# A change to a kernel

A Trainium2 kernel in Tile. Each change is traced through the code before it is run; then its result is given, and at the end why.

## The inputs

From the reference program:

~~~python
D_MODEL = 1024
BATCH = 1
SEQ = 256
DEPTH = 2
D_FF = 2816
FFN_RES_SCALE = 0.5
RMS_EPS = 1e-6
PLE_DIM = 256
QBLK = 128
A_HEADS = 8
A_KV_HEADS = 2
A_GROUP = A_HEADS // A_KV_HEADS
A_HEAD_DIM = 64
WINDOW = 128
B_HEADS = 8
B_Q_LORA = 256
B_KV_LORA = 128
B_NOPE_DIM = 64
B_ROPE_DIM = 32
B_V_DIM = 64
ROPE_THETA = 10000.0
C_HEADS = 16
C_HEAD_DIM = 64
FORGET_BIAS_CENTER = 3.0
N_EVEN = (DEPTH + 1) // 2
N_ODD = DEPTH // 2
EVEN_IN_SPLITS = (A_HEADS * A_HEAD_DIM, A_KV_HEADS * A_HEAD_DIM, A_KV_HEADS * A_HEAD_DIM, B_Q_LORA, B_KV_LORA, B_ROPE_DIM)
EVEN_IN_DIM = A_HEADS * A_HEAD_DIM + 2 * A_KV_HEADS * A_HEAD_DIM + B_Q_LORA + B_KV_LORA + B_ROPE_DIM
EVEN_MIX_DIM = A_HEADS * A_HEAD_DIM + B_HEADS * B_V_DIM
ODD_MIX_DIM = C_HEADS * C_HEAD_DIM
ODD_IN_DIM = 3 * ODD_MIX_DIM + C_HEADS
DEPTH_2 = 1
N_MEM = 256
EPS = 1e-6
NEG = -1e30
MOBA_HEADS = 8
MOBA_HD = 64
MOBA_WIDTH = MOBA_HEADS * MOBA_HD
MOBA_BLOCK = 256
MOBA_TOPK = 3
Q_CHUNK = 128
GMLP_GROUPS = 8
def setup_inputs(seed=0):
    out = dict(first_inputs(seed))
    for name, value in second_inputs(seed + 1).items():
        if name != "x":
            out[name + "_2"] = value
    return out
def setup_inputs(seed=0):
    import zlib
    import numpy as np
    out = dict(_drawn_inputs(seed))
    spreads = {}
    factors = {'ple_norm': 2.811,
     'ev_sinks': 3.7,
     'ev_cq_norm': 4.412,
     'ev_ckv_norm': 3.123,
     'norm_mix_g_2': 4.866,
     'gmlp_norm_g_2': 8.0,
     'norm_xa_g_2': 8.0,
     'norm_mem_g_2': 8.0,
     'norm_ffn_g_2': 30.88,
     'final_g_2': 31.968}
    for name, (base, spread) in spreads.items():
        noise = np.random.default_rng([zlib.crc32(name.encode()), seed]).standard_normal(out[name].shape)
        drawn = base * np.exp(spread * noise) if base else spread * noise
        out[name] = __import__('jax').numpy.asarray(drawn.astype(out[name].dtype))
    for name, factor in factors.items():
        out[name] = (out[name] * factor).astype(out[name].dtype)
    return out
~~~

## The kernel

This version passes the check below. Parts that the changes do not touch are left out, as marked.

~~~python
import numpy as np
import concourse.bass as bass
import concourse.tile as tile
from concourse import mybir
F = mybir.dt.float32
R = mybir.dt.float32r
I32 = mybir.dt.int32
U32 = mybir.dt.uint32
AF = mybir.ActivationFunctionType
OP = mybir.AluOpType
AX = mybir.AxisListType
D = 1024
S = 256
FF = 2816
NCH = FF // 256
EPS = 1e-6
NEG = -1e30
PIECE = 1024
NHL = 7
NRAW = 4
LAG = 5.2
# ... lines 22 to 28 stand in the diff
         "ffa_norm1", "mix_norm1", "ffb_norm1", "ple_norm1",
         "norm_mix_g_2", "norm_xa_g_2", "norm_mem_g_2", "norm_ffn_g_2"]
class Unit:
    __slots__ = ("blocks", "cost", "fn", "piece", "views")
    def __init__(self, fn, cost, blocks=()):
        self.fn, self.cost, self.blocks = fn, cost, list(blocks)
        self.piece = None
def cut(x, w):
    return x.rearrange("p (a b) -> p a b", b=w)
def gap(cost):
    return Unit(None, cost)
class Body:
    def __init__(self, tc, ap):
        self.tc, self.nc, self.ap = tc, tc.nc, ap
        self.ev, self.od, self.xa, self.m2, self.pe = {}, {}, {}, {}, {}
    def sb(self, shape, dt, tag, bufs=1):
        return self.pool.tile(shape, dt, name=tag, tag=tag, bufs=bufs)
    def slot(self, tag, bufs, n, dt=F):
        return self.sb([128, n], dt, tag, bufs)
    def short(self, dt=F):
        return self.slot("s", 10, 512, dt)
    def ps(self, shape, tag):
        bufs = 2 if tag[0] == "a" else 1
        full = self.psum.tile([128, 512], F, name=tag, tag=tag, bufs=bufs)
        n = int(np.prod(shape[1:]))
        v = full[:shape[0], :n]
        if len(shape) == 3:
            v = v.rearrange("p (a b) -> p a b", a=shape[1])
        elif len(shape) == 4:
            v = v.rearrange("p (a b c) -> p a b c", a=shape[1], b=shape[2])
        return v
    def mm3(self, out, xh, xl, wh, wl, start, stop):
        t = self.nc.tensor
        t.matmul(out, xh, wh, start=start, stop=False)
        t.matmul(out, xh, wl, start=False, stop=False)
        t.matmul(out, xl, wh, start=False, stop=stop)
    def lin(self, t, key, nk, cols, getx, tag, done, group=None):
        w = sum(c[1] for c in cols)
        per = group or max(1, PIECE // w)
        st = {}
        for k0 in range(0, nk, per):
            ks = list(range(k0, min(nk, k0 + per)))
            def fn(wv, ks=ks):
                if ks[0] == 0:
                    st["ps"] = self.ps([128, w], tag)
                for (wh, wl), k in zip(wv, ks):
                    xh, xl = getx(k)
                    self.mm3(st["ps"], xh, xl, wh, wl, k == 0, k == nk - 1)
                if ks[-1] == nk - 1:
                    done(st["ps"])
            yield Unit(fn, 3 * w * len(ks) / 2400.0, [(key, k, tuple(cols)) for k in ks])
    def lin2(self, t, key, nk, getx, tags, done, last_split=True):
        st = {}
        n = nk - 2 if last_split else nk
        for k in range(n):
            def fn(wv, k=k):
                if k == 0:
                    st[0], st[1] = self.ps([128, 512], tags[0]), self.ps([128, 512], tags[1])
                xh, xl = getx(k)
                for hf in range(2):
                    self.mm3(st[hf], xh, xl, wv[hf][0], wv[hf][1], k == 0, k == nk - 1)
                if k == nk - 1:
                    done(0, st[0])
                    done(1, st[1])
# ... lines 93 to 96 left out
            def fn(wv, hf=hf):
                if nk == 2:
                    st[hf] = self.ps([128, 512], tags[hf])
                for i, k in enumerate((nk - 2, nk - 1)):
                    xh, xl = getx(k)
                    self.mm3(st[hf], xh, xl, wv[i][0], wv[i][1], k == 0, k == nk - 1)
                done(hf, st[hf])
# ... lines 104 to 116 left out
    def split_T(self, src, n, dh, dl, tag, gain=None, scale=None):
# ... lines 118 to 121 left out
        if gain is None:
            if scale is None:
                nc.scalar.activation(dh, tp, AF.Copy)
                nc.vector.tensor_tensor(dl, tp, dh.bitcast(F), op=OP.subtract)
            else:
                nc.scalar.activation(dh, tp, AF.Copy, scale=scale)
                nc.vector.scalar_tensor_tensor(dl, tp, scale, dh.bitcast(F), op0=OP.mult, op1=OP.subtract)
        else:
            for j in range(n):
                nc.scalar.activation(dh[:, j, :], tp[:, j, :], AF.Copy, scale=gain[:, j:j + 1])
# ... lines 132 to 146 left out
            def fn(_):
                if hf == 0:
                    (newx or self.new_x)(t)
                s = self.h[t] if src is None else src(t)
                self.split_T(s[:, 512 * hf:512 * hf + 512], 4, self.xH[t][:, 4 * hf:4 * hf + 4, :],
                             self.xL[t][:, 4 * hf:4 * hf + 4, :], f"{'pm'[hf]}{t}",
                             gain=self.gcols[:, gi + 4 * hf:gi + 4 * hf + 4])
                if hf == 1:
                    ss = self.sumsq(s, 1024)
                    self.rs[t] = self.sb([128, 1], F, f"{rname}{t}", 2)
                    self.rsqrt(ss, 1024, self.rs[t])
# ... lines 158 to 162 left out
    def ffn(self, t, key, normname):
# ... lines 164 to 168 left out
        def gu(c):
# ... lines 170 to 175 left out
            return list(self.lin(t, key + "gu", 8, [(256 * c, 256), (FF + 256 * c, 256)], self.getx(t), f"m{t}", done))
# ... lines 177 to 183 left out
                def fn(wv, i=i):
                    if c == 0 and i == 0:
                        acc[0], acc[1] = self.ps([128, 512], f"a{t}"), self.ps([128, 512], f"a{t}")
                    if last and i == 0:
                        tr(c)
                    h, l = aT[c]
                    for j in range(2):
                        k, hf = (j, i) if last else (i, j)
                        self.mm3(acc[hf], h[:, k, :], l[:, k, :], wv[j][0], wv[j][1],
                                 c == 0 and k == 0, last and k == 1)
                    if last:
                        hs = self.h[t][:, 512 * i:512 * i + 512]
                        nc.vector.scalar_tensor_tensor(hs, acc[i], 0.5, hs, op0=OP.mult, op1=OP.add)
# ... lines 197 to 205 left out
                def fn(wv, f0=f0, c=c):
                    tr(c - 1)
                    f0(wv)
# ... lines 209 to 213 left out
    def ple(self, t, i):
        nc = self.nc
        pp = {}
        def load(_):
# ... lines 218 to 221 left out
            nc.scalar.activation(pp["H"], raw, AF.Copy)
# ... lines 223 to 226 left out
        ns = list(self.norm(t, f"ple_norm{i}"))
# ... lines 228 to 243 left out
    def attn(self, t, nh, nk, qk, v, hd, out, scale, mask=None, sink=None, cq=None, ptags=("p", "m")):
# ... lines 245 to 250 left out
            def fn(_):
                hb = G if nk == 1 else 2
                s = [cut(self.short(), 256) for _ in range(2)]
                sm = self.sb([128, 6, G], F, "sm", 4)
                mx, neg, den = sm[:, 0], sm[:, 1], sm[:, 2]
                for b in range(0, G, hb):
                    ps = self.ps([128, hb, K], f"a{t}")
                    for j in range(hb):
                        q, ks = qk(g * G + b + j)
                        for c, kk in enumerate(ks):
                            nc.tensor.matmul(ps[:, j, 128 * c:128 * c + 128], q, kk, start=True, stop=True)
                    for j in range(hb):
                        m, o, i = mask(g * G + b + j), s[(b + j) // 2][:, (b + j) % 2, :K], ps[:, j, :]
                        if m is None:
                            m = self.mask[:, :128].unsqueeze(1).to_broadcast([128, nk, 128])
                            o, i = cut(o, 128), cut(i, 128)
                        nc.vector.tensor_tensor_reduce(
                            out=o, in0=i, in1=m, op0=OP.add, op1=OP.max, scale=scale, scalar=-3e38,
                            accum_out=mx[:, b + j:b + j + 1])
                if sink is not None:
                    nc.vector.tensor_tensor(mx, mx, sink(g), op=OP.max)
                if cq is not None:
                    nc.vector.tensor_tensor(sm[:, 3], mx, cq(g), op=OP.add)
                    nc.vector.tensor_tensor(neg, cq(g), sm[:, 3], op=OP.subtract)
                else:
                    nc.vector.tensor_scalar(neg, mx, -1.0, None, op0=OP.mult)
                for j in range(G):
                    e = s[j // 2][:, j % 2, :K]
                    nc.scalar.activation(e, e, AF.Exp, bias=neg[:, j:j + 1], accum_out=den[:, j:j + 1])
                if sink is not None:
                    nc.gpsimd.tensor_tensor(sm[:, 3], sink(g), mx, op=OP.subtract)
                    nc.scalar.activation(sm[:, 4], sm[:, 3], AF.Exp)
                    nc.gpsimd.tensor_tensor(den, den, sm[:, 4], op=OP.add)
                nc.vector.reciprocal(sm[:, 5], den)
                st[g] = (s, sm)
            return Unit(fn, 1.7 if nk == 2 else 1.7)
        def trans(g):
            def fn(_):
                s, sm = st[g]
                hb = 4 // nk
                pT = []
                for i, b in enumerate(range(0, G, hb)):
                    tp = self.ps([128, hb, nk, 128], f"{ptags[i % len(ptags)]}{t}")
                    for j in range(hb):
                        for c in range(nk):
                            nc.tensor.transpose(tp[:, j, c, :], s[(b + j) // 2][:, (b + j) % 2, 128 * c:128 * c + 128],
                                                self.ident)
                    p = self.sb([128, 512], F, "pTs", 4).rearrange("p (a b c) -> p a b c", a=hb, b=nk)
                    if i % 2:
                        nc.vector.tensor_copy(p, tp)
                    else:
                        nc.scalar.activation(p, tp, AF.Copy)
                    pT.append(p)
                st[g] = (pT, sm)
            return Unit(fn, 1.0)
        def pv(g):
            def fn(_):
                pT, sm = st.pop(g)
                hb = 4 // nk
                po = self.ps([128, G, hd], f"{ptags[0]}{t}")
                for j in range(G):
                    vs = v(g * G + j)
                    for c in range(nk):
                        nc.tensor.matmul(po[:, j, :], pT[j // hb][:, j % hb, c, :], vs[c], start=c == 0, stop=c == nk - 1)
                nc.vector.tensor_tensor(out(g), po, sm[:, 5].unsqueeze(2).to_broadcast([128, G, hd]), op=OP.mult)
# ... lines 316 to 329 left out
        sb = cs[:, 1].unsqueeze(1).to_broadcast([128, nh, half])
# ... lines 331 to 335 left out
    def heads_T(self, src, w, n, dst, tag):
# ... lines 337 to 340 left out
        nc.scalar.activation(dst, tp[:w], AF.Copy)
# ... lines 342 to 346 left out
    def even(self, t):
        nc = self.nc
        yield from self.norm(t, "mix_norm0")
        V = self.ev.setdefault(t, {})
        def e0(ps):
            V["kt"] = self.slot("KT", 2, 2048)
# ... lines 353 to 364 left out
            nc.scalar.activation(V["e0"], ps, AF.Copy, scale=self.rs[t])
# ... lines 366 to 372 left out
        def e1(ps):
            nc.scalar.activation(V["ak"], ps[:, :128], AF.Copy, scale=self.rs[t])
            nc.scalar.activation(V["av"], ps[:, 128:], AF.Copy, scale=self.rs[t])
        def e2(ps):
            nc.scalar.activation(V["aq"], ps, AF.Copy, scale=self.rs[t])
# ... lines 378 to 383 left out
        us = list(self.lin(t, "ev_in", 8, [(672, 512)], self.getx(t), f"m{t}", e2))
# ... lines 385 to 391 left out
        def uq0(ps):
            nc.scalar.activation(V["qcat"][:, :, :64], ps.rearrange("p (h d) -> p h d", h=8), AF.Copy, scale=V["rq"])
        def uq1(ps):
            qr = V["qr"]
            nc.scalar.activation(qr, ps, AF.Copy, scale=V["rq"])
# ... lines 397 to 400 left out
        def kv(hf, ps):
            if hf == 0:
                nc.scalar.activation(V["kcat"][:, :, :64], ps.rearrange("p (h d) -> p h d", h=8), AF.Copy,
                                     scale=V["rkv"])
            else:
                nc.scalar.activation(V["v"], ps, AF.Copy, scale=V["rkv"])
# ... lines 407 to 412 left out
        a = list(self.attn(
# ... lines 414 to 417 left out
            def fn(_):
                if nm == "qcat":
                    V["qcatT", hf] = cut(self.short(), 128)
                    d = V["qcatT", hf]
                else:
                    d = V["kcatT"][:, 4 * hf:4 * hf + 4, :]
                self.heads_T(V[nm][:, 4 * hf:4 * hf + 4, :], 96, 4, d[:96], f"p{t}")
# ... lines 425 to 433 left out
            def fn(_):
                if hf == 0:
                    self.new_x(t)
                self.split_T(O()[:, 512 * hf:512 * hf + 512], 4, self.xH[t][:, 4 * hf:4 * hf + 4, :],
                             self.xL[t][:, 4 * hf:4 * hf + 4, :], f"m{t}")
            return Unit(fn, 0.5)
        b = list(self.attn(
# ... lines 441 to 456 left out
    def odd(self, t):
        nc = self.nc
        yield from self.norm(t, "mix_norm1")
        V = self.od.setdefault(t, {})
# ... lines 461 to 468 left out
        fu = list(self.lin(t, "od_in", 8, [(3072, 16)], self.getx(t), f"p{t}", fdone, group=8))
        yield from fu
        def cat(nm, hf, w):
            def done(ps):
# ... lines 473 to 476 left out
                nc.scalar.activation(V[nm][:, 8 * hf:8 * hf + 8, :64], ps.rearrange("p (h d) -> p h d", h=8), AF.Copy,
                                     scale=self.rs[t])
            return done
        def vdone(hf):
            def done(ps):
                if hf == 0:
                    V["v"] = self.slot("V", 2, 1024)
                nc.scalar.activation(V["v"][:, 512 * hf:512 * hf + 512], ps, AF.Copy, scale=self.rs[t])
# ... lines 485 to 495 left out
        def catT(nm, g):
            def fn(_):
                if nm == "q":
                    V["qT", g] = cut(self.slot("qT", 4, 512), 128)
                    d = V["qT", g]
                else:
                    if g == 0:
                        V["kT"] = cut(self.slot("KT", 2, 2048), 128)
                    d = V["kT"][:, 4 * g:4 * g + 4, :]
                self.heads_T(V[nm][:, 4 * g:4 * g + 4, :], 65, 4, d[:65], f"p{t}")
# ... lines 506 to 509 left out
        us = list(self.lin(t, "od_in", 8, [(0, 512)], self.getx(t), f"m{t}", cat("q", 0, 65)))
        us += list(self.lin(t, "od_in", 8, [(512, 512)], self.getx(t), f"m{t}", cat("q", 1, 65)))
# ... lines 512 to 515 left out
        us = list(self.lin(t, "od_in", 8, [(2048, 512)], self.getx(t), f"m{t}", vdone(0)))
        us += list(self.lin(t, "od_in", 8, [(2560, 512)], self.getx(t), f"m{t}", vdone(1)))
# ... lines 518 to 522 left out
        b = list(self.attn(
# ... lines 524 to 528 left out
            def fn(_):
                if hf == 0:
                    self.new_x(t)
                self.split_T(O()[:, 512 * hf:512 * hf + 512], 4, self.xH[t][:, 4 * hf:4 * hf + 4, :],
                             self.xL[t][:, 4 * hf:4 * hf + 4, :], f"m{t}")
# ... lines 534 to 545 left out
    def memkv(self, t):
        nc = self.nc
        V = self.xa.setdefault(t, {})
# ... lines 549 to 559 left out
            def fn(_):
                self.split_T(V["mem"][:, 512 * hf:512 * hf + 512], 4, *V["m"][hf], f"p{t}",
                             gain=self.gcols[:, gi + 4 * hf:gi + 4 * hf + 4])
            return fn
        def kdone(ps):
            V["kn"] = cut(self.sb([128, 512], F, "rope", 2), 128)
            nc.scalar.activation(V["kn"].rearrange("p a b -> p (a b)"), ps, AF.Copy, scale=V["rm"])
        def vdone(ps):
            nc.scalar.activation(V["v"], ps, AF.Copy, scale=V["rm"])
# ... lines 569 to 572 left out
        us = list(self.lin(t, "xa_kv", 8, [(512, 512)], x, f"m{t}", vdone))
        return ([Unit(load, 0.0)], [Unit(half(0), 0.5), Unit(half(1), 0.5)],
                list(self.lin(t, "xa_kv", 8, [(0, 512)], x, f"m{t}", kdone)), us[:1] + [Unit(kT, 0.5)] + us[1:])
    def fin1(self, t):
        nc = self.nc
        def fn(_):
            fin_g = self.slot("E", 2, 1024)
            self.row(fin_g, "final_norm", 1024)
            ss = self.sumsq(self.h[t], 1024)
            r = self.sb([128, 1], F, "rf", 2)
            self.rsqrt(ss, 1024, r)
            for hf in range(2):
                hs = self.h[t][:, 512 * hf:512 * hf + 512]
                nc.vector.scalar_tensor_tensor(hs, hs, r, fin_g[:, 512 * hf:512 * hf + 512], op0=OP.mult, op1=OP.mult)
        yield Unit(fn, 0.0)
    def mix2(self, t):
        nc = self.nc
        V = self.m2.setdefault(t, {})
        yield from self.norm(t, "norm_mix_g_2")
        x = self.getx(t)
        def qk(nm):
            def done(ps):
                if nm == "k":
                    V["c1"], V["c2"] = self.slot("C1", 2, 1040), self.slot("C2", 2, 1040)
                    V["kt"], V["vs"] = self.slot("KT", 2, 2048), self.slot("V", 2, 1024)
# ... lines 598 to 603 left out
                nc.scalar.activation(raw, ps, AF.Copy, scale=self.rs[t])
# ... lines 605 to 609 left out
            def fn(_):
                self.heads_T(V[nm].rearrange("p (n w) -> p n w", n=4), 128, 4, V[nm + "T"], f"p{t}")
            return Unit(fn, 0.5)
        def vdone(ps):
            nc.scalar.activation(V["v"], ps, AF.Copy, scale=self.rs[t])
# ... lines 615 to 632 left out
        a = list(self.attn(
# ... lines 634 to 636 left out
        gv = list(self.lin(t, "in2", 8, [(2048, 512)], x, f"m{t}", gelu("v_")))
# ... lines 638 to 664 left out
        for nm, c0 in (("ga", 2560), ("gb", 3584)):
            for hf in range(2):
                us += list(self.lin(t, "in2", 8, [(c0 + 512 * hf, 512)], x, f"m{t}", gate(nm, hf)))
# ... lines 668 to 684 left out
            def fn(_):
                if hf == 0:
                    self.new_x(t)
                self.split_T(V["ga"][:, 512 * hf:512 * hf + 512], 4, self.xH[t][:, 4 * hf:4 * hf + 4, :],
                             self.xL[t][:, 4 * hf:4 * hf + 4, :], f"{'pm'[hf]}{t}", scale=0.5)
# ... lines 690 to 694 left out
        us = list(self.lin2(t, "out2", 8, self.getx(t), (f"a{t}", f"a{t}"), self.residual(t)))
        yield us[0]
        yield from mload
        yield from us[1:5]
        yield from mT
        yield from us[5:]
        yield self.mark(t, "mix2")
        yield from self.cross(t, mk, mv)
    def cross(self, t, mk, mv):
        nc = self.nc
        V = self.xa[t]
        ns = list(self.norm(t, "norm_xa_g_2"))
        yield from mk
        yield from ns[1:3]
        yield from mv
        def qdone(ps):
            w = self.slot("E", 2, 1024)
            V["q"], V["qT"] = cut(w[:, :512], 128), cut(w[:, 512:], 128)
            nc.scalar.activation(V["q"].rearrange("p a b -> p (a b)"), ps, AF.Copy, scale=self.rs[t])
        yield from self.lin(t, "xa_q", 8, [(0, 512)], self.getx(t), f"m{t}", qdone)
        yield gap(0.7)
        def qT(_):
            self.heads_T(V["q"], 128, 4, V["qT"], f"p{t}")
        yield Unit(qT, 0.5)
        yield gap(0.7)
        O = self.sb_later(V, "out", [128, 1024], "ao", 2)
        a = list(self.attn(
            t, 4, 2, lambda h: (V["qT"][:, h, :], [self.xa[c]["kT"][:, h, :] for c in range(2)]),
            lambda h: [self.xa[c]["v"][:, 128 * h:128 * h + 128] for c in range(2)],
            128, lambda g: cut(O()[:, :512], 128), 128.0 ** -0.5, mask=lambda h: None))
        yield a[0]
        yield gap(3.0)
        yield a[1]
        yield gap(1.0)
        yield a[2]
        yield gap(1.0)
        def oT(_):
            self.new_x(t)
            self.split_T(O()[:, :512], 4, self.xH[t][:, :4], self.xL[t][:, :4], f"p{t}")
        yield Unit(oT, 0.5)
        yield gap(1.0)
        yield from self.lin2(t, "xa_o", 4, self.getx(t), (f"a{t}", f"a{t}"), self.residual(t))
    def units(self, t):
        for i in range(2):
            yield from self.ffn(t, f"ffa{i}", f"ffa_norm{i}")
            yield self.mark(t, f"ffa{i}")
            yield from (self.even(t) if i == 0 else self.odd(t))
            yield self.mark(t, f"mix{i}")
            yield from self.ffn(t, f"ffb{i}", f"ffb_norm{i}")
            if i == 0 and t == 1:
                yield Unit(self.stage2, 0.0)
            yield self.mark(t, f"ffb{i}")
            yield from self.ple(t, i)
            yield self.mark(t, f"ple{i}")
        yield from self.fin1(t)
        yield self.mark(t, "fin1")
        yield from self.mix2(t)
        yield self.mark(t, "xa")
# ... lines 753 to 760 stand in the diff
        pass
    def weights(self, units):
        self.pieces = []
        cur = 0
        for u in units[0]:
            if not u.blocks:
                continue
            w = sum(sum(c[1] for c in b[2]) for b in u.blocks)
            assert w <= PIECE
            if not self.pieces or cur + w > PIECE:
                self.pieces.append([])
                cur = 0
            u.piece = (len(self.pieces) - 1, cur)
            self.pieces[-1] += u.blocks
            cur += w
        it = iter([u for u in units[0] if u.blocks])
        for u in units[1]:
            if u.blocks:
                o = next(it)
                assert o.blocks == u.blocks
                u.piece = o.piece
        self.widths = [sum(sum(c[1] for c in b[2]) for b in p) for p in self.pieces]
        self.offs = np.concatenate([[0], np.cumsum([128 * w for w in self.widths])]).tolist()
        self.items = []
        for j in range(128 + DAHEAD):
            if j >= DAHEAD:
                self.items.append(("U", j - DAHEAD))
            if j < 128:
                self.items.append(("D", j))
        n = len(self.pieces)
        self.slots = [p % NHL for p in range(n)] + [m % NP for m in range(len(self.items))]
        last = {}
        self.prev = []
        for p, sl in enumerate(self.slots):
            self.prev.append(last.get(sl, -1))
            last[sl] = p
    def pack(self, get):
        out = np.empty(self.offs[-1], np.float32)
        for p, off, n in zip(self.pieces, self.offs, self.widths):
            v = out[off:off + 128 * n].reshape(128, n)
            c = 0
            for key, k, cols in p:
                for c0, w in cols:
                    v[:, c:c + w] = get(key)[128 * k:128 * k + 128, c0:c0 + w]
                    c += w
        return out
    def load_piece(self, p):
        n = len(self.pieces)
        if p < n:
            w, off = self.widths[p], self.offs[p]
            src = self.ap["ws"][off:off + 128 * w].rearrange("(p w) -> p w", w=w)
        else:
            w = PIECE
            kind, j = self.items[p - n]
            src = self.ap["wdn"][j] if kind == "D" else self.ap["wup"][:, j, :]
        raw = self.sb([128, PIECE], F, "raw", NRAW)[:, :w]
        self.nc.sync.dma_start(raw, src)
        self.raw[p] = raw
    def split(self, p):
        nc = self.nc
        while self.next_load < len(self.slots) and self.next_load < p + NRAW:
            self.load_piece(self.next_load)
            self.next_load += 1
        src = self.raw.pop(p)
        w = src.shape[-1]
        h, l = (self.slot(f"w{x}{self.slots[p]}", 1, PIECE, R)[:, :w] for x in "HL")
        nc.scalar.activation(h, src, AF.Copy)
        nc.vector.tensor_tensor(l, src, h.bitcast(F), op=OP.subtract)
        self.hl[p] = (h, l)
    def prefetch(self, upto, oldest):
        while self.next_split < len(self.slots) and self.next_split <= upto and self.prev[self.next_split] < oldest:
            self.split(self.next_split)
            self.next_split += 1
    def run_units(self, units):
        pos = [0, 0]
        clock = [0.0, 0.0]
        need = []
        for t in range(2):
            n, last = [0] * (len(units[t]) + 1), len(self.pieces)
            n[-1] = last
            for i in range(len(units[t]) - 1, -1, -1):
                if units[t][i].piece is not None:
                    last = units[t][i].piece[0]
                n[i] = last
            need.append(n)
        self.prefetch(AHEAD, 0)
        while pos[0] < len(units[0]) or pos[1] < len(units[1]):
            t = 0
            if pos[0] >= len(units[0]) or (clock[0] - clock[1] >= LAG and pos[1] < len(units[1])):
                t = 1
            old = need[1][pos[1]]
            u0 = units[0][pos[0]] if pos[0] < len(units[0]) else None
            if t == 0 and u0.piece is not None and u0.piece[0] >= self.next_split and self.prev[u0.piece[0]] >= old:
                t = 1
            u = units[t][pos[t]]
            if u.fn is not None:
                wv = []
                if u.piece is not None:
                    p, c = u.piece
                    self.prefetch(p, old)
                    assert p < self.next_split
                    h, l = self.hl[p]
                    for b in u.blocks:
                        w = sum(x[1] for x in b[2])
                        wv.append((h[:, c:c + w], l[:, c:c + w]))
                        c += w
                u.fn(wv)
            clock[t] += u.cost
            pos[t] += 1
            self.prefetch(need[0][pos[0]] + AHEAD, need[1][pos[1]])
    def peer_q(self, t):
        nc = self.nc
        V = self.pe.setdefault(t, {})
        gi = GAINS.index("norm_ffn_g_2") * 8
        def rs(_):
            ss = self.sumsq(self.h[t], 1024)
            V["r"] = self.sb([128, 1], F, "rf", 2)
            self.rsqrt(ss, 1024, V["r"])
            V["xn"] = [self.short() for _ in range(2)]
            for hf in range(2):
                nc.scalar.activation(V["xn"][hf], self.h[t][:, 512 * hf:512 * hf + 512], AF.Copy, scale=V["r"])
        def half(hf):
            def fn(_):
                k = slice(4 * hf, 4 * hf + 4)
                self.split_T(V["xn"][hf], 4, self.xH[t][:, k, :], self.xL[t][:, k, :],
                             f"{'pm'[hf]}{t}", gain=self.gcols[:, gi + 4 * hf:gi + 4 * hf + 4])
            return fn
        def qdone(c):
            def done(ps):
                V["q", c] = cut(self.slot("qT", 4, 512), 128)
                nc.scalar.activation(V["q", c], cut(ps, 128), AF.Copy)
            return done
        def qT(c):
            def fn(_):
                V["qT", c] = cut(self.slot("pTs", 4, 512), 128)
                self.heads_T(V.pop(("q", c)), 128, 4, V["qT", c], f"p{t}")
            return Unit(fn, 0.4)
        def best(c):
            def fn(_):
                if c == 0:
                    w = self.slot("C1", 2, 1040)
# ... lines 902 to 912 stand in the diff
        yield gap(4.5)
        yield Unit(half(0), 0.5)
        yield Unit(half(1), 0.5)
        yield gap(2.5)
        for c in range(4):
            us = list(self.lin(t, "peer_q", 8, [(512 * c, 512)], self.getx(t), f"m{t}", qdone(c)))
# ... lines 919 to 933 stand in the diff
        for j, x in enumerate(srcs):
            nc.vector.max(v[:, j, :8], x)
        for j, x in enumerate(srcs):
            nc.vector.match_replace(out=mr[:, j], in_to_replace=v[:, j, :8], in_values=x, imm_value=-3e38)
        for j, x in enumerate(srcs):
            nc.vector.max_index(iu[:, j, :8], v[:, j, :8], x)
        for j, x in enumerate(srcs):
            nc.vector.max(v[:, j, 8:], mr[:, j])
        for j, x in enumerate(srcs):
            nc.vector.max_index(iu[:, j, 8:], v[:, j, 8:], mr[:, j])
    def peer_sel(self, t):
        nc = self.nc
        V = self.pe[t]
        def cand(_):
            w = self.slot("C2", 2, 1040)
            V["c"] = cut(w[:, :8 * NC], NC)
            V["e"] = cut(w[:, 512:512 + 8 * NC], NC)
            v = V["v"].rearrange("p (h u) k -> p h u k", u=2)
            nc.vector.tensor_copy(V["if"], V["iu"])
            f = V["if"].rearrange("p (h u) k -> p h u k", u=2)
            nc.vector.tensor_scalar(f[:, :, 0, :], f[:, :, 0, :], 128.0, None, op0=OP.mult)
            o = 0
            for a in range(8):
                n = PAIRS[a]
                for eng, d, x in ((nc.vector, V["c"], v), (nc.gpsimd, V["e"], f)):
                    eng.tensor_tensor(d[:, :, o:o + n], x[:, :, 1, :n],
                                      x[:, :, 0, a:a + 1].to_broadcast([128, 8, n]), op=OP.add)
                o += n
            for eng, d, x in ((nc.vector, V["c"], v), (nc.gpsimd, V["e"], f)):
                eng.tensor_tensor(d[:, :, o:], x[:, :, 0, 8:], x[:, :, 1, 0:1].to_broadcast([128, 8, 8]), op=OP.add)
            w = self.slot("V", 2, 1024)
            names = ["tv", "tp", "tf", "ex", "es", "ei", "i1"]
            for i, nm in enumerate(names):
                V[nm] = w[:, 128 * i:128 * i + 128]
            V["sum"], V["rec"] = w[:, 896:904], w[:, 904:912]
        def top(hs):
            def fn(_):
                self.top16([V["c"][:, h, :] for h in hs], NC, cut(V["tv"], 16)[:, hs[0]:hs[-1] + 1],
                           cut(V["tp"], 16).bitcast(U32)[:, hs[0]:hs[-1] + 1])
            return fn
        def soft(_):
            tv, ex = cut(V["tv"], 16), cut(V["ex"], 16)
            nc.vector.tensor_copy(V["tf"], V["tp"].bitcast(U32))
            nc.vector.tensor_tensor(ex, tv, tv[:, :, 0:1].to_broadcast([128, 8, 16]), op=OP.subtract)
            nc.scalar.activation(V["ex"], V["ex"], AF.Exp)
            nc.vector.reduce_sum(V["sum"], ex, axis=AX.X)
            nc.vector.reciprocal(V["rec"], V["sum"])
            nc.vector.tensor_tensor(ex, ex, V["rec"].unsqueeze(2).to_broadcast([128, 8, 16]), op=OP.mult)
        def dec(h):
            def fn(_):
                eq = cut(self.slot("E", 2, 1024)[:, :16 * NC], NC)
                nc.vector.tensor_tensor(eq, self.iota[:, :NC].unsqueeze(1).to_broadcast([128, 16, NC]),
                                        cut(V["tf"], 16)[:, h, :].unsqueeze(2).to_broadcast([128, 16, NC]),
                                        op=OP.is_equal)
                nc.gpsimd.tensor_tensor(eq, eq, V["e"][:, h, :].unsqueeze(1).to_broadcast([128, 16, NC]), op=OP.mult)
                V["eq", h] = eq
            return fn
        def red(h):
            def fn(_):
                nc.vector.reduce_sum(cut(V["es"], 16)[:, h, :], V.pop(("eq", h)), axis=AX.X)
            return fn
        def fin(_):
            ei, i1 = V["ei"].bitcast(I32), V["i1"].bitcast(I32)
            nc.vector.tensor_copy(ei, V["es"])
            nc.vector.tensor_scalar(i1, ei, 7, None, op0=OP.logical_shift_right)
            nc.vector.tensor_scalar(ei, ei, 127, None, op0=OP.bitwise_and)
            nc.vector.tensor_copy(V["tf"], i1)
            nc.vector.tensor_copy(V["es"], ei)
            V["sl"] = cut(self.slot("rope", 2, 512), 128)
        def finT(_):
            ps = self.ps([128, 3, 128], f"p{t}")
# ... lines 1005 to 1010 stand in the diff
        yield Unit(soft, 1.0)
        for h in range(8):
            yield Unit(dec(h), 0.9)
            if h > 0:
                yield Unit(red(h - 1), 0.9)
        yield Unit(red(7), 0.9)
        yield Unit(fin, 0.8)
        yield gap(1.0)
        yield Unit(finT, 0.0)
    def peer_coef(self):
        nc = self.nc
        W = {}
        def hot(q):
            def fn(_):
                sl = self.pe[q // 32]["sl"]
                A, B = (cut(self.slot(n, 4, 512), 128) for n in ("pTs", "qT"))
                for i in range(4):
                    c = (4 * q + i) % 128
                    nc.gpsimd.tensor_scalar(A[:, i, :], self.iota, sl[:, 0, c:c + 1], None, op0=OP.is_equal)
                    nc.vector.tensor_scalar(B[:, i, :], self.iota, sl[:, 1, c:c + 1], sl[:, 2, c:c + 1],
                                            op0=OP.is_equal, op1=OP.mult)
                W[q] = A, B
            return fn
        def prod(q):
            def fn(_):
                A, B = W.pop(q)
                ps = self.ps([128, 4, 128], f"p{q % 2}")
                for i in range(4):
                    nc.tensor.matmul(ps[:, i, :], A[:, i, :], B[:, i, :], start=True, stop=True)
                if q % 4 == 0:
                    W["st"] = cut(self.slot("KT", 2, 2048), 16)
                o = 4 * (q % 4)
                nc.scalar.activation(W["st"][:, :, o:o + 4].rearrange("p i t -> p t i"), ps, AF.Copy)
                if q % 4 == 3:
                    nc.scalar.dma_start(self.coef[q // 4], W["st"])
            return fn
        for q in range(64 + 3):
            if q < 64:
                yield Unit(hot(q), 1.1)
            if q >= 3:
                yield Unit(prod(q - 3), 0.2)
    def load_coef(self, b):
        x = self.slot("KT", 2, 2048).rearrange("p (g i t) -> p g i t", g=16, i=8)
        self.nc.sync.dma_start(x, self.coef[:, :, 8 * b:8 * b + 8, :].rearrange("g p i t -> p g i t"))
        self.cb[b] = x
    def prep(self, j):
        nc = self.nc
        if j % 8 == 0:
            if j == 0:
                self.load_coef(0)
            if j + 8 < 128:
                self.load_coef(j // 8 + 1)
        ca = self.slot("qT", 4, 512)[:, :256]
        nc.gpsimd.tensor_tensor(cut(ca, 16), cut(self.act.pop(j), 16), self.cb[j // 8][:, :, j % 8, :],
                                op=OP.mult)
        w = self.slot("pTs", 4, 512, R)
        h, l = w[:, :256], w[:, 256:]
        nc.scalar.activation(h, ca, AF.Copy)
        nc.vector.tensor_tensor(l, ca, h.bitcast(F), op=OP.subtract)
        self.ca[j] = h, l
    def experts(self):
        nc = self.nc
        n0 = len(self.pieces)
        self.act, self.cb, self.ca = {}, {}, {}
        y = {}
        ring = [(f"w{x}{i}", 1, 1024) for i in range(NP, NHL) for x in "HL"] + [("s", 10, 512)] * 10 \
# ... lines 1077 to 1083 stand in the diff
                if j == 0:
                    for u in bg[at:]:
                        if u.fn is not None:
                            u.fn(None)
                    at = len(bg)
                    for i in range(2):
                        self.prep(i)
                    y = {(t, hf): self.ps([128, 512], f"a{t}") for t in range(2) for hf in range(2)}
                if j + 2 < 128:
                    self.prep(j + 2)
            self.prefetch(n0 + m, n0 + m)
            wh, wl = self.hl.pop(n0 + m)
            if kind == "D":
                if j % 2 == 0:
                    if not room:
                        tag, bufs, n = ring[nring % len(ring)]
                        w = cut(self.slot(tag, bufs, n)[:, :n // 512 * 512], 512)
                        room = [w[:, i] for i in range(n // 512)]
                        nring += 1
                    pair = room.pop(0)
                    self.act[j], self.act[j + 1] = pair[:, :256], pair[:, 256:]
                    ps = self.ps([128, 2, 256], f"m{j // 2 % 2}")
                for k in range(8):
                    c = slice(128 * k, 128 * k + 128)
                    xh, xl = (x[:, k].rearrange("p a b -> p (a b)") for x in (self.xjH, self.xjL))
                    nc.tensor.matmul(ps[:, j % 2, :], wh[:, c], xh, start=k == 0, stop=False)
                    nc.tensor.matmul(ps[:, j % 2, :], wh[:, c], xl, start=False, stop=False)
                    nc.tensor.matmul(ps[:, j % 2, :], wl[:, c], xh, start=False, stop=k == 7)
                if j % 2 == 1:
                    nc.scalar.activation(cut(pair, 256), ps, AF.Gelu_apprx_tanh)
            else:
                ch, cl = self.ca.pop(j)
                for t in range(2):
                    c = slice(128 * t, 128 * t + 128)
                    for hf in range(2):
                        d = slice(512 * hf, 512 * hf + 512)
                        self.mm3(y[t, hf], ch[:, c], cl[:, c], wh[:, d], wl[:, d], j == 0, j == 127)
            self.prefetch(n0 + m + AHEAD, n0 + m + 1)
            while at < len(bg) and clock < BG * (m + 1):
                if bg[at].fn is not None:
                    bg[at].fn(None)
                clock += bg[at].cost
                at += 1
        g = self.slot("ao", 2, 1024)
        self.row(g, "final_g_2", 1024)
        for t in range(2):
            for hf in range(2):
                hs = self.h[t][:, 512 * hf:512 * hf + 512]
                nc.vector.tensor_tensor(hs, y[t, hf], hs, op=OP.add)
            self.on_mark(t, "peer")
            ss = self.sumsq(self.h[t], 1024)
            r = self.sb([128, 1], F, "rf", 2)
            self.rsqrt(ss, 1024, r)
            for hf in range(2):
                c = slice(512 * hf, 512 * hf + 512)
                hs = self.h[t][:, c]
                nc.vector.scalar_tensor_tensor(hs, hs, r, g[:, c], op0=OP.mult, op1=OP.mult)
                nc.sync.dma_start(self.ap["out"][128 * t:128 * t + 128, c], hs)
# ... lines 1142 to 1191 left out
        self.raw, self.hl, self.next_load, self.next_split = {}, {}, 0, 0
        with tc.tile_pool(name="sb", bufs=1) as self.pool, \
                tc.tile_pool(name="ps", bufs=1, space=bass.MemoryType.PSUM) as self.psum, \
# ... lines 1195 to 1265 left out
def kernel(**inputs):
# ... lines 1267 to 1270 left out
    with tile.TileContext(nc) as tc:
        ap = {}
        body = Body(tc, ap)
        units = [list(body.units(t)) for t in range(2)]
# ... lines 1275 to 1283 left out
~~~

## The check

Each version is built for the chip and then run in the instruction-level simulator with its race detector on. The run must end, and the outputs must be finite and agree with the reference within bounds. A version can fail by a data race, a semaphore race, a deadlock, NaN or inf, wrong values, a read of memory that it has not written, or a refusal by the build. The simulator fills memory that was never written with NaN and refuses most reads of bytes that still belong to an earlier tile. Tile gives a tile its slot at its first write; tiles of one tag take their slots in the order in which the code first writes them, while other ready work may be reordered; a deadlock over slots is found when the kernel is built.

## Change 1, to the kernel above

~~~diff
--- before.py
+++ after.py
@@ -22,7 +22,7 @@
 AHEAD = 2
 NP = 3
 DAHEAD = 88
-BG = 1.3
+BG = 1.7
 PAIRS = [16 // (a + 1) for a in range(16)]
 NC = sum(PAIRS)
 GAINS = ["ffa_norm0", "mix_norm0", "ffb_norm0", "ple_norm0",
@@ -753,8 +753,6 @@
         if t == 1:
             yield Unit(self.stage3, 0.0)
         yield from self.peer_q(t)
-        if t == 0:
-            yield from self.peer_sel(t)
     def mark(self, t, name):
         return Unit(lambda _: self.on_mark(t, name), 0.0)
     def on_mark(self, t, name):
@@ -902,11 +900,12 @@
                     V["v"] = cut(w[:, :256], 16)
                     V["iu"] = cut(w[:, 256:512], 16).bitcast(U32)
                     V["if"] = cut(w[:, 512:768], 16)
+                    V["s"] = cut(self.slot("KT", 2, 2048), 128)
                 ps = self.ps([128, 4, 128], f"a{t}")
                 q = V.pop(("qT", c))
                 for j in range(4):
                     nc.tensor.matmul(ps[:, j, :], q[:, j, :], self.subT[:, 4 * c + j, :], start=True, stop=True)
-                self.top16([ps[:, j, :] for j in range(4)], 128, V["v"][:, 4 * c:4 * c + 4], V["iu"][:, 4 * c:4 * c + 4])
+                nc.scalar.activation(V["s"][:, 4 * c:4 * c + 4], ps, AF.Copy)
             return Unit(fn, 1.0)
         yield gap(1.2)
         yield Unit(rs, 0.0)
@@ -919,15 +918,25 @@
             yield us[0]
             if c > 0:
                 yield qT(c - 1)
+            if t == 0 and c > 1:
+                yield self.pick(t, c - 2, 0)
             yield us[1]
             yield us[2]
             if c > 0:
                 yield best(c - 1)
+            if t == 0 and c > 1:
+                yield self.pick(t, c - 2, 1)
             yield us[3]
         yield gap(0.7)
         yield qT(3)
         yield gap(0.7)
         yield best(3)
+    def pick(self, t, c, i):
+        def fn(_):
+            V = self.pe[t]
+            k = slice(4 * c + 2 * i, 4 * c + 2 * i + 2)
+            self.top16([V["s"][:, j, :] for j in range(k.start, k.stop)], 128, V["v"][:, k], V["iu"][:, k])
+        return Unit(fn, 2.1)
     def top16(self, srcs, n, v, iu):
         nc = self.nc
         mr = cut(self.slot("junk", 1, 512), 128)[:, :, :n]
@@ -1005,6 +1014,9 @@
             for j, nm in enumerate(("tf", "es", "ex")):
                 nc.tensor.transpose(ps[:, j, :], V[nm], self.ident)
             nc.scalar.activation(V["sl"][:, :3, :], ps, AF.Copy)
+        for c in range(2 if t == 0 else 0, 4):
+            yield self.pick(t, c, 0)
+            yield self.pick(t, c, 1)
         yield Unit(cand, 2.0)
         for i in range(0, 8, 4):
             yield Unit(top(list(range(i, i + 4))), 2.4)
@@ -1077,7 +1089,7 @@
             + [("ao", 2, 1024)] * 2 + [("E", 2, 1024)] * 2 + [("V", 2, 1024)] * 2 + [("C1", 2, 1040)] * 2 \
             + [("C2", 2, 1040)] * 2
         room, nring = [], 0
-        bg = list(self.peer_sel(1)) + list(self.peer_coef())
+        bg = list(self.peer_sel(0)) + list(self.peer_sel(1)) + list(self.peer_coef())
         clock, at = 0.0, 0
         for m, (kind, j) in enumerate(self.items):
             if kind == "U":
~~~

### Trace

1. Hunks in order.
- `BG = 1.7` changes how fast background units are emitted in `experts`.
- `peer_sel(0)` leaves `units(0)`.
- `best(0)` allocates `V["s"]`, tag `KT`, 2 bufs, viewed as [128,16,128]. `best(c)` copies `ps` (tag `a{t}`) into rows 4c..4c+3 on ScalarE and no longer calls `top16`.
- For t=0, `peer_q` yields `pick(t, c-2, 0/1)` when c>1. `pick` runs `top16` on two rows (tags `junk`, `C1`).
- `peer_sel` starts with the remaining picks.
- `bg` becomes sel(0), sel(1), coef.

2. Does every pick have its source and run exactly once? For t=0, at c=2 `pick(0,0,0)` and `pick(0,0,1)` read rows 0,1 and 2,3, and `best(0)` ran in the c=1 trip. At c=3 the picks of c=1 read rows 4..7, and `best(1)` ran in the c=2 trip. `range(2 if t == 0 else 0, 4)` gives c=2,3, rows 8..15, after `best(3)`, which ends `peer_q`. For t=1 all eight picks stand in `peer_sel(1)`. Sixteen rows are covered for each t, once each. `cand`, which reads `V["v"]` and `V["iu"]`, follows them.

3. Shapes. With c=3, i=1, `k = slice(14, 16)`; `V["s"][:, j, :]` is [128,128], `V["v"][:, k]` is [128,2,16], and `top16` indexes j=0,1. `mr` is [128,4,128], of which rows 0 and 1 are written and then read. `V["iu"]` is already a U32 view. The ScalarE copy has a [128,4,128] fp32 PSUM source and an fp32 SBUF destination, both legal. A Copy to fp32 carries the scores into the same top-16 comparison. `match_replace` now has SBUF sources and outputs starting at partition 0, so the VectorE hazard of two SBUF inputs in different quadrants does not arise.

4. Names. `pick` fetches `self.pe[t]` when it runs. `peer_sel(0)` evaluates `V = self.pe[t]` when `bg` is listed, after `units` filled `self.pe` through `setdefault`. The closures of `peer_q` write the same dictionary.

5. Can `KT` lock? Before `s(0)`, `mix2` allocates `V["kt"]` for each t. `s(0)` is first written about 18.6 into `peer_q(0)` (1.2+4.5+1.0+2.5, four units of 1.28, then 1.28+0.4+2.56). Stream 1 trails by about 5.2, so its cross attention is already emitted, and with it any reader of either `kt`. `s(1)` comes next. The next user is `W["st"]` in `prod(0)`, behind both selections in `bg`, so both `s` tiles have had their last read. `load_coef` is later still. What else lives in `KT` in the omitted lines of stream 1 cannot be seen, but nothing printed in `peer_q` takes it.

6. Can the expert ring take a slot that a delayed selection still needs? Before U0 item m is D m. The ring gives 8 `w` tiles × 2 = pairs 0..15, `s` pairs 16..25, `ao` 26..29, `E` 30..33, `V` 34..37, `C1` 38..41, `C2` 42..45. So `E` is taken first at m=60, `V` at m=68, `C1` at 76, `C2` at 84. An activation pair held there is freed only by `prep`, after the coefficients, so a `dec` wanting `E` after both `E` tiles went to the ring would be a deadlock.

7. Times. sel(0): 4×2.1=8.4, cand 2, tops 4.8, soft 1, dec and red 16×0.9=14.4, fin 0.8, gap 1: 32.4. sel(1): 16.8+24=40.8. Sum 73.2. `clock < BG * (m + 1)` emits that by m of about 43. The last `E` request of `dec(7)` thus stands well before m=60, `V` is done before 68, and `C1` and `C2` before 76 and 84. With the old 1.3 the figure would be about 56, still short of 60. Omitted gaps would have to add over 25 units to reach 60.

8. Between the two selections: `C2` has two tiles, `V` two, `rope` two (`sl`). sel(0)'s `sl` lives on through `hot(31)`, sel(1)'s through `hot(63)`; no printed later code takes a third `rope`. `E` has at most two live eq tiles, since `red(h-1)` follows `dec(h)` and precedes `dec(h+1)`. The first ring use of `s` at m=32 meets no reader of `s` in `bg`.

9. Coefficients: 64×1.1+64×0.2=83.2, total 156.4 against 1.7×88=149.6. The rest is flushed at U0 by `for u in bg[at:]`, before `self.prep(i)`. So `load_coef(0)` comes after all 16 writes of `coef` in code order. `pTs` and `qT` hold four live q, equal to 4 bufs.

10. Picks add 8.4 to clock 0 only, while LAG is 5.2. Does stream 1 overtake stream 0 on the weights? Stream 0 reaches 35.34 before the second unit of c=3; stream 1 must then pass 30.14 and has emitted that unit, ending at 30.32. So it leads by a unit or so at the end. `prefetch` guards only with `need[1]`. In the middle a piece leading by one or two displaces piece p-7, which stream 0 has passed, so nothing is lost.

11. The end: after stream 1 emits piece n-1, need[1] is n while stream 0 still owes piece n-1. Then `upto` is n+1 and `prev[n] < n` holds, so items 0 and 1 may be split for slots 0 and 1. If (n-1)%7 is 0 or 1, the new `wH`/`wL` tile is coded before stream 0's last read of the old one. `self.hl[n-1]` still names the old tile, and its release depends on all accessors, so the new write waits. Stream 0's matmuls need only the old tile, `xH`, `xL` and their own `m0` bank, none of which depends on the new tile; other ready work may go first. No cycle forms in the printed code. n itself cannot be formed, as parts are omitted.

12. Guards in `run_units`: when pos[1] ends, `pos[1] < len(units[1])` keeps t=0, and `old` is n, so the switch to t=1 through `prev >= old` cannot fire. `assert p < self.next_split` holds since prev = p-7 < p. Piece matching takes only units with blocks; picks have none.

13. PSUM: `pick` uses none. `finT(0)` takes `p0`, `prod` takes `p0`/`p1`, D takes `m0`/`m1`, and y takes `a0`/`a1`, whose last reader is now the ScalarE copy in `best(3)`. Tile orders same-bank accesses between engines.

14. Weighing: no certain fault appears. The riskiest new access is `V["s"]` in `KT`, held over into the expert phase; it is closed by the `bg` order, which puts `peer_coef` after both selections. The next is the slot reuse of step 11, closed by release on all accessors. The forecast is a pass, with a small remainder for a slot deadlock.

Verdict before the run: it passes the check (chance of passing: 86 in 100).

### Result

The version deadlocked.

~~~text
DeadlockException: Deadlock detected!
Tile wH1_11607 (needed by I-11609, InstActivation from kernel.py::825) is waiting for a slot of tag 'wH1' (without tag= or offset=, a tile's tag is its name) of pool 'sb' (bufs=1); all of that tag's slots are held by wH1_11525.
Tile raw_11649 (needed by I-11650, InstDMACopy from kernel.py::815) is waiting for a slot of tag 'raw' (without tag= or offset=, a tile's tag is its name) of pool 'sb' (bufs=4); all of that tag's slots are held by raw_11502, raw_11523, raw_11579, raw_11605.
If the tiles on a line above must be live at the same time, raise bufs= for their tag or give some of them another tag.
[cut]
~~~

## Trying a fix

The build reports `wH1_11607`, needed by the `split` activation I-11609, waiting on `wH1_11525`. `raw_11649` waits behind it, since that split must still read one of four raw tiles; the message is cut after that. A split loads one raw tile, so loads 11523, 11579 and 11605 mark three successive splits, and 11525 and 11607 belong to pieces two apart. Both use slot 1, which only the boundary allows: piece n-1 by `p % NHL`, item 1 by `m % NP`. Step 11 named this case and dismissed it. The picks' 8.4 units on clock 0 let stream 1 finish piece n-1 first, so `need[1]` is n and the guard opens while stream 0 owes its reads. A repair can make both streams bound eviction; the guard in `run_units` covers every slot, at both of its calls.

~~~diff
--- before.py
+++ after.py
@@ -847,5 +847,5 @@
             if pos[0] >= len(units[0]) or (clock[0] - clock[1] >= LAG and pos[1] < len(units[1])):
                 t = 1
-            old = need[1][pos[1]]
+            old = min(need[0][pos[0]], need[1][pos[1]])
             u0 = units[0][pos[0]] if pos[0] < len(units[0]) else None
             if t == 0 and u0.piece is not None and u0.piece[0] >= self.next_split and self.prev[u0.piece[0]] >= old:
@@ -866,5 +866,5 @@
             clock[t] += u.cost
             pos[t] += 1
-            self.prefetch(need[0][pos[0]] + AHEAD, need[1][pos[1]])
+            self.prefetch(need[0][pos[0]] + AHEAD, min(need[0][pos[0]], need[1][pos[1]]))
     def peer_q(self, t):
         nc = self.nc
~~~

Item 1 is now split only after both streams have emitted piece n-1, so no weight tile is replaced in code before its last reader. A leading stream 1 needs `prev = p - 7` below stream 0's piece, which a lead of one or two satisfies, so the assert should hold. The switch to stream 1 is unchanged, because `prev[p] < p`. What remains is a second slot cycle in `KT` or in the expert ring through omitted lines; a pass is likelier. Chance of passing: 78 in 100.

The patched version passed the check.

The run confirms that bounding eviction by both streams removes the deadlock (the patched version was not run on a chip); it does not show what held stream 0's matmuls back. The patch cures the fault and keeps the change whole, giving up the early splits of items 0 and 1. "The picks' 8.4 units on clock 0" is the total of four; when stream 1 emitted its last `us[3]`, three were charged, 6.3.

## Why change 1 failed

`prefetch` is meant to refill a slot in code only after both streams have emitted their reads of the piece it holds. The rule is the code's own: `self.prev[self.next_split] < oldest` in `prefetch`. Before the change stream 1 trailed, so `need[1]` was the older need and a one-sided guard was enough. What kept stream 0's remaining matmuls from going first is not printed.

On a chip. The build stops while the instructions are being ordered, so no program exists and nothing reaches a chip.

The trace in hindsight. Step 11 reached the exact place and closed it wrongly. It said "the new write waits" and "other ready work may go first", and concluded that no cycle forms. That assumed that stream 0's later matmuls could always be scheduled past a stalled split, with only their direct operands checked, and the build refused it.

Step 10's numbers recount correctly (35.34, 30.14, 30.32), but it stopped at "a unit or so". Carried on, with the clocks starting level, stream 0 is at 37.90 after `us[2]` and stream 1 at 32.60 before `us[3]`. The difference, 5.30, exceeds 5.2, so stream 1 goes first. Step 14 then ranked a slot deadlock as a small remainder, though the guard exists to stop it. The patched version keeps the costs of the picks and still passes, so stream 1's lead does no harm once the guard counts both streams.

To carry over. When a change adds cost to one of two interleaved streams, check whether the slot guard still follows the stream that is behind. If a ring's next tile is written in code before the old tile's last reader, treat it as a likely slot deadlock unless that reader and the work it waits for can be scheduled past the stalled write, even when the reader's direct operands look ready.
